# A change to a kernel

A Trainium2 kernel in Tile. Each change is traced through the code before it is run; then its result is given, and at the end why.

## The inputs

From the reference program:

~~~python
D_MODEL = 1024
BATCH = 1
SEQ = 1024
DEPTH = 1
N_MEM = 256
D_MIX = D_MODEL
D_A = D_MIX // 4
D_B = D_MIX // 4
D_C = D_MIX // 2
H_A = 4
H_B = 4
H_C = 4
DH_A = D_A // H_A
DH_B = D_B // H_B
DH_C = D_C // H_C
CHUNK = 128
CONV_B = 31
CONV_C = 4
CONV_F = 3
N_XHEADS = 4
DH_X = D_MODEL // N_XHEADS
D_FF = ((8 * D_MODEL // 3 + 255) // 256) * 256
D_IN = 2 * D_A + 2 * D_B + 2 * D_C + 2 * H_C
RMS_EPS = 1e-6
LN_EPS = 1e-5
CHUNK_2 = 64
D_MIX_2 = D_MODEL
SWA_HEAD_DIM = 64
SWA_HEADS = (D_MIX_2 // 2) // SWA_HEAD_DIM
SWA_KV_HEADS = 2
SWA_WIDTH = SWA_HEADS * SWA_HEAD_DIM
SWA_KV_WIDTH = SWA_KV_HEADS * SWA_HEAD_DIM
WINDOW = 128
WINDOW_CHUNKS = WINDOW // CHUNK_2
HGRN_HEAD_DIM = 128
HGRN_WIDTH = D_MIX_2 - SWA_WIDTH
HGRN_HEADS = HGRN_WIDTH // HGRN_HEAD_DIM
IN_SIZES = (SWA_WIDTH, SWA_KV_WIDTH, SWA_KV_WIDTH,
            HGRN_WIDTH, HGRN_WIDTH, HGRN_WIDTH, HGRN_WIDTH)
D_IN_2 = sum(IN_SIZES)
IN_SPLITS = [int(v) for v in np.cumsum(IN_SIZES)[:-1]]
def setup_inputs(seed=0):
    out = dict(first_inputs(seed))
    for name, value in second_inputs(seed + 1).items():
        if name != "x":
            out[name + "_2"] = value
    return out
def setup_inputs(seed=0):
    import zlib
    import numpy as np
    out = dict(_drawn_inputs(seed))
    spreads = {}
    factors = {'b_igate': 42.587,
     'ln_a_g': 8.0,
     'ln_a_b': 8.0,
     'conv_b_b': 2.668,
     'gn_b_g': 5.74,
     'gn_b_b': 4.96,
     'conv_c_b': 2.8,
     'hn_c_g': 5.831,
     'skip_c': 8.0,
     'norm_x_g': 8.0,
     'norm_mem_g': 8.0,
     'norm_ffn_g': 3.353,
     'conv_f_b': 4.245,
     'sinks_2': 64.0,
     'hgrn_lb_2': 6.256}
    for name, (base, spread) in spreads.items():
        noise = np.random.default_rng([zlib.crc32(name.encode()), seed]).standard_normal(out[name].shape)
        drawn = base * np.exp(spread * noise) if base else spread * noise
        out[name] = __import__('jax').numpy.asarray(drawn.astype(out[name].dtype))
    for name, factor in factors.items():
        out[name] = (out[name] * factor).astype(out[name].dtype)
    return out
~~~

## The kernel

This version passes the check below. Parts that the changes do not touch are left out, as marked.

~~~python
from contextlib import ExitStack, contextmanager
import concourse.bass as bass
import concourse.tile as tile
from concourse import mybir
F32 = mybir.dt.float32
F32R = mybir.dt.float32r
I32 = mybir.dt.int32
U32 = mybir.dt.uint32
AF = mybir.ActivationFunctionType
ALU = mybir.AluOpType
AX = mybir.AxisListType
PSUM = bass.MemoryType.PSUM
DRAM = bass.MemoryType.DRAM
P = 128
T = 512
NK = 8
NFF = 22
RMS_EPS = 1e-6
# ... lines 19 to 21 left out
_COLS = [
    ("norm_mix_g", 8), ("norm_x_g", 8), ("norm_mem_g", 8), ("norm_ffn_g", 8), ("final_g", 8),
    ("g_mix_pre_2", 8), ("g_mix_post_2", 8), ("g_mem_2", 8), ("g_x_pre_2", 8), ("g_x_post_2", 8),
    ("g_ffn_pre_2", 8), ("g_ffn_post_2", 8),
# ... lines 26 to 30 left out
_COFF = {}
# ... lines 32 to 36 left out
class Prog:
    def __init__(self, tc, ins, out, ctx, dbg=None):
        self.tc = tc
        self.nc = tc.nc
        self.I = ins
        self.out = out
        self.ctx = ctx
        self.dbg = dbg or {}
    def setup(self):
        nc, ctx, tc = self.nc, self.ctx, self.tc
        pool = lambda name, bufs, **kw: ctx.enter_context(tc.tile_pool(name=name, bufs=bufs, **kw))
# ... lines 48 to 54 stand in the diff
        self.small = pool("small", 4)
        self.dram = pool("dram", 1, space=DRAM)
        self.psd = pool("psd", 3, space=PSUM)
        self.psm = pool("psm", 3, space=PSUM)
        self.psx = pool("psx", 1, space=PSUM)
        self.psc = pool("psc", 1, space=PSUM)
        self.side = []
        c = self.const
        self.cols = c.tile([P, NCOLS], F32, name="cols")
        nc.sync.dma_start(self.cols, self.I["cols"])
        self.ident = c.tile([P, P], F32, name="ident")
        nc.gpsimd.memset(self.ident, 1.0)
        nc.gpsimd.affine_select(out=self.ident, in_=self.ident, pattern=[[-1, P]],
                                compare_op=ALU.is_equal, fill=0.0, base=0, channel_multiplier=1)
        self.ones_d = c.tile([P, P], F32, name="ones_d")
        nc.gpsimd.memset(self.ones_d, 1.0 / 1024.0)
        self.hD = [[self.dram.tile([P, T], F32, name=f"hD{t}_{d}") for d in range(NK)] for t in range(2)]
        self.kvD = [None, None]
    def col(self, name, i=0, n=1):
        o, _ = _COFF[name]
        return self.cols[:, o + i:o + i + n]
    def mm(self, out, lhsT, rhs, start=True, stop=True):
        self.nc.tensor.matmul(out, lhsT=lhsT, rhs=rhs, start=start, stop=stop)
    @contextmanager
    def hp(self, off=500):
        with self.tc.high_priority(offset=off):
            yield
    def ev(self):
        return self.hp(700)
    def tick(self, n=1, width=2):
        for _ in range(n):
            for g in self.side[:width]:
                try:
                    next(g)
                except StopIteration:
                    self.side.remove(g)
    def drain(self):
        while self.side:
            self.tick()
    def split_into(self, hi, lo, src, scale=None):
        nc = self.nc
        if scale is None:
            nc.scalar.activation(hi, src, AF.Copy)
            nc.vector.tensor_tensor(lo, src, hi.bitcast(F32), ALU.subtract)
        else:
            nc.scalar.activation(hi, src, AF.Copy, scale=scale)
            nc.vector.scalar_tensor_tensor(lo, src, scale, hi.bitcast(F32), ALU.mult, ALU.subtract)
    def blk(self):
        return tuple(self.mp.tile([P, 516], F32R, tag="m", name="blk")[:, :T] for _ in range(2))
    @contextmanager
    def lp(self, off=1200):
        with self.tc.high_priority(offset=-off):
            yield
    def m(self, n=T):
        return self.mp.tile([P, 516], F32, tag="m", name="mt")[:, :n]
    def wload(self, src, n, unit):
        nc = self.nc
        out = []
        with self.ev():
            raw = self.rawp.tile([P, 1024], F32, tag="raw", name="raw")
            nc.sync.dma_start(raw[:, :n], src)
            for o in range(0, n, unit):
                w = min(unit, n - o)
                s = self.wsp.tile([P, 2, 528], F32R, tag="ws", name="ws")
                self.split_into(s[:, 0, :w], s[:, 1, :w], raw[:, o:o + w])
                out.append((s, w))
        return out
    def wblocks(self, src, nk):
        res = []
        for s, w in self.wload(src, nk * P, 512):
            for o in range(0, w, P):
                res.append((s[:, 0, o:o + P], s[:, 1, o:o + P]))
        return res
    def fmm(self, ps, xs, ws):
        n = len(xs)
        for k in range(n):
            xh, xl = xs[k]
            wh, wl = ws[k]
            self.mm(ps, wh, xh, start=(k == 0), stop=False)
            self.mm(ps, wh, xl, start=False, stop=False)
            self.mm(ps, wl, xh, start=False, stop=(k == n - 1))
    def dblock(self, xs, ws, n=T):
        self.tick()
        ps = self.psd.tile([P, T], F32, tag="d", name="psd")[:, :n]
        self.fmm(ps, xs, ws)
        return ps
    def fblock(self, xs, src, n=T):
        return self.dblock(xs, self.wblocks(src, len(xs)), n)
    def xweights(self, src, cw):
        res = []
        for kp in range(4):
            s, _ = self.wload(src[kp], 2 * cw, 2 * cw)[0]
            for j in range(2):
                res.append((s[:, 0, j * cw:(j + 1) * cw], s[:, 1, j * cw:(j + 1) * cw]))
        return res
    def xblock(self, xs, ws, tb, cw):
        self.tick()
        ps = self.psd.tile([P, T], F32, tag="d", name="psd")[:, :cw]
        c = slice(tb * P, (tb + 1) * P)
        for k in range(NK):
            xh, xl = xs[k]
            wh, wl = ws[k]
            self.mm(ps, xh[:, c], wh, start=(k == 0), stop=False)
            self.mm(ps, xl[:, c], wh, start=False, stop=False)
            self.mm(ps, xh[:, c], wl, start=False, stop=(k == NK - 1))
# ... lines 160 to 166 stand in the diff
        for _ in range(3):
            v.scalar_tensor_tensor(t_, r_, -0.5, r_, ALU.mult, ALU.mult)
            v.tensor_tensor(t_, t_, ms, ALU.mult)
            v.scalar_tensor_tensor(r_, t_, 1.5, r_, ALU.add, ALU.mult)
# ... lines 171 to 184 stand in the diff
        nb = n // P
        pc = self.psc.tile([P, T], F32, tag="c", name="pc")
        for i in range(nb):
            self.mm(pc[:, i * P:(i + 1) * P], acc[:, i * P:(i + 1) * P], self.ones_d)
        ms = self.smallt()
        nc.vector.tensor_scalar(ms[:, :nb], pc[:, 0:n:P], eps, None, ALU.add)
        return ms[:, :nb]
    def rms_cols(self, acc, n=T):
        return self.rsqrt(self.mean_cols(acc, n), n // P, "rk")
    def rms_bcast(self, r, n=T):
        R = self.psx.tile([P, T], F32, tag="x", name="R")
        for i in range(n // P):
# ... lines 197 to 207 stand in the diff
    def kv_units(self, layer, gname, wk, wv):
        nc = self.nc
        st = {}
        kD = [self.dram.tile([P, 2, 256], F32, name=f"kD{layer}_{h}") for h in range(4)]
        vD = [self.dram.tile([P, 2, 256], F32, name=f"vD{layer}_{h}") for h in range(4)]
        self.kvD[layer] = (kD, vD)
        def start():
# ... lines 215 to 242 stand in the diff
                R = self.rms_bcast(st["r"], 256)
                st["R"] = self.m(256)
                nc.scalar.activation(st["R"], R, AF.Copy)
            kt = self.hlp.tile([P, 2, 256], F32, tag="hl", name="kst")
            for j in range(2):
                ps = self.fblock(st["xs"], wk[2 * h + j], 256)
# ... lines 249 to 262 stand in the diff
        qs = [[None, None] for _ in range(4)]
        ks = [None] * 4
        pT = [None] * 4
        def q(h, j):
            ps = self.fblock(xs, wq[2 * h + j])
            b = self.blk()
            with self.ev():
                self.split_into(*b, ps, 0.0625)
            qs[h][j] = b
            if j == 1:
                ks[h] = loadsplit(kD[h])
        def S(h):
            kh, kl = ks[h]
            es = []
            for t2 in range(2):
                sc = self.psm.tile([P, 2, 256], F32, tag="m", name="sc")
                for i in range(2):
                    c = slice((2 * t2 + i) * P, (2 * t2 + i + 1) * P)
                    for j in range(2):
                        qh, ql = qs[h][j]
                        k = slice(j * 256, j * 256 + 256)
                        self.mm(sc[:, i], qh[:, c], kh[:, k], start=(j == 0), stop=False)
                        self.mm(sc[:, i], qh[:, c], kl[:, k], start=False, stop=False)
                        self.mm(sc[:, i], ql[:, c], kh[:, k], start=False, stop=(j == 1))
                nm = self.smallt("nm", 4)
                nc.vector.tensor_reduce(nm[:, 0:2], sc, axis=AX.X, op=ALU.max, negate=True)
                e = self.m().rearrange("p (a b) -> p a b", a=2)
                for i in range(2):
                    nc.scalar.activation(e[:, i], sc[:, i], AF.Exp, bias=nm[:, i:i + 1],
                                         accum_out=nm[:, 2 + i:3 + i])
                r = self.smallt("rx", 2)
                nc.vector.reciprocal(r, nm[:, 2:4])
                for i in range(2):
                    nc.vector.tensor_scalar(e[:, i], e[:, i], r[:, i:i + 1], None, ALU.mult)
                es.append(e)
            ess[h] = es
        def TR(h):
            es = ess.pop(h)
            pT[h] = []
            for mb in range(2):
                ps = self.psm.tile([P, T], F32, tag="m", name="pT")
                for tb in range(4):
                    nc.tensor.transpose(ps[:, tb * P:(tb + 1) * P],
                                        es[tb // 2][:, tb % 2, mb * P:(mb + 1) * P], self.ident)
                b = self.blk()
                self.split_into(*b, ps)
                pT[h].append(b)
            ks[h] = loadsplit(vD[h])
        def PV(h):
            vh, vl = ks[h]
            for j in range(2):
                ps = self.psd.tile([P, T], F32, tag="d", name="psd")
                for mb in range(2):
                    ph, pl = pT[h][mb]
                    vs = slice(mb * 256 + j * P, mb * 256 + (j + 1) * P)
                    self.mm(ps, vh[:, vs], ph, start=(mb == 0), stop=False)
                    self.mm(ps, vh[:, vs], pl, start=False, stop=False)
                    self.mm(ps, vl[:, vs], ph, start=False, stop=(mb == 1))
                b = self.blk()
                self.split_into(*b, ps)
                outs.append(b)
        def do(plan):
            for w in plan.split():
                if w[0] == "q":
                    q(int(w[1]), int(w[2]))
                else:
# ... lines 329 to 335 stand in the diff
        acc = self.newacc()
        def step(d):
            hl = self.hload(self.hD[t][d] if src is None else src[t, d])
            ps = self.fblock(xs, w[d])
            y = self.m()
            with self.ev():
                self.nc.vector.tensor_tensor(y, ps, hl, ALU.add)
            self.nc.sync.dma_start(self.hD[t][d], y)
            self.sumsq(acc, y, d == 0)
        return step, acc
    def proj_plain(self, xs, w):
        acc = self.newacc()
        blocks = []
        def step(d):
            ps = self.fblock(xs, w[d])
            y = self.m()
            with self.ev():
                self.nc.scalar.activation(y, ps, AF.Copy)
# ... lines 354 to 372 stand in the diff
                yield
# ... lines 374 to 382 stand in the diff
            if k == 3:
                yield
    def split_y(self, ys):
        out = []
        for y in ys:
            b = self.blk()
# ... lines 389 to 395 stand in the diff
        groups = list(zip(cuts[:-1], cuts[1:]))
# ... lines 397 to 403 stand in the diff
            if layer == 0:
                gb = self.m(T + 2)
                with self.ev():
                    nc.scalar.activation(gb[:, 2:T + 2], ps, AF.Copy)
                if t == 0:
                    nc.gpsimd.memset(gb[:, 0:2], 0.0)
                    nc.gpsimd.tensor_copy(self.halo_f[:, j], gb[:, T:T + 2])
                else:
                    nc.gpsimd.tensor_copy(gb[:, 0:2], self.halo_f[:, j])
                cw = lambda i: self.col("conv_f_w", 3 * j + i)
                nc.vector.tensor_scalar(g, gb[:, 0:T], cw(0), self.col("conv_f_b", j), ALU.mult, ALU.add)
                nc.vector.scalar_tensor_tensor(g, gb[:, 1:T + 1], cw(1), g, ALU.mult, ALU.add)
                nc.vector.scalar_tensor_tensor(g, gb[:, 2:T + 2], cw(2), g, ALU.mult, ALU.add)
# ... lines 417 to 421 left out
        def up_b(t, j, ws, g):
            ps = self.dblock(xs[t], ws)
            with self.ev():
                nc.vector.tensor_tensor(g, g, ps, ALU.mult)
            b = self.blk()
            self.split_into(*b, g)
            gs[t][j] = b
        def up(j, ts):
            ws = self.wblocks(wup[2 * j], NK)
            g = [up_a(t, j, ws) for t in ts]
# ... lines 432 to 442 stand in the diff
                        hl = self.hload(self.hD[t][d])
                        with self.ev():
                            nc.vector.tensor_tensor(ya[t][d], ps, hl, ALU.add)
                    else:
                        with self.ev():
# ... lines 448 to 456 stand in the diff
                for t in range(2):
                    if t == 1:
                        self.drain()
                    for j in range(j0, j1):
                        up(j, [t])
            else:
                for j in range(j0, j1):
                    up(j, [0, 1])
            if gi < last:
# ... lines 466 to 475 stand in the diff
        self.wqkv = [self.m() for _ in range(3)]
        for i in range(3):
            nc.sync.dma_start(self.wqkv[i], I["wqkv"][i])
            self.wqkv[i] = self.wqkv[i].rearrange("p (h e) -> p h e", h=4)
        self.wsT = self.m().rearrange("p (a b) -> p a b", a=4)
        nc.sync.dma_start(self.wsT, I["wsT"])
        nc.gpsimd.affine_select(out=self.wsT, in_=self.wsT, pattern=[[0, 4], [1, P]],
                                compare_op=ALU.is_ge, fill=0.0, base=0, channel_multiplier=-1)
        self.bsb = self.m(256).rearrange("p (a b) -> p a b", a=2)
# ... lines 485 to 489 left out
        nc.gpsimd.affine_select(out=self.maskpos, in_=self.maskpos, pattern=[[1, P]],
                                compare_op=ALU.is_ge, fill=MASKED, base=0, channel_multiplier=-1)
# ... lines 492 to 503 left out
        self.st = [self.m(516), self.m(516)]
    def state(self, h, c):
        o = ((h % 2) * 2 + c % 2) * 129
        return self.st[h // 2][:, o:o + 129]
    def mix1_vgates(self, t, xs):
        nc, I = self.nc, self.I
        ws = self.xweights(I["winv"], 264)
        vg = [self.m(), self.m()]
        st = self.smallt("bst", 24, bufs=2)
        mv = self.smallt("bmv", 8, bufs=2)
        for tb in range(4):
            ps = self.xblock(xs, ws, tb, 264)
# ... lines 516 to 520 left out
            nc.vector.bn_stats(st[:, tb * 6:tb * 6 + 6], v)
            nc.vector.bn_aggr(mv[:, tb * 2:tb * 2 + 2], st[:, tb * 6:tb * 6 + 6])
        ve = self.smallt("ve", 4)
        nc.vector.tensor_scalar(ve, mv[:, 1:8:2], LN_EPS, None, ALU.add)
# ... lines 525 to 534 left out
        nc, I = self.nc, self.I
# ... lines 536 to 553 left out
        nc, I = self.nc, self.I
        ps = self.fblock(xs, I["win1"][4 + b])
# ... lines 556 to 558 left out
        ps = self.fblock(xs, I["win1"][2 + b])
# ... lines 560 to 567 left out
        acc = self.m()
# ... lines 569 to 574 left out
    def mix1_conf2(self, b, acc, ys):
# ... lines 576 to 579 left out
        sq = self.m()
# ... lines 581 to 585 left out
        ve = self.smallt("ve", 8)
# ... lines 587 to 590 left out
        rb = self.m()
        nc.vector.tensor_copy(rb.rearrange("p (a b) -> p a b", b=64), r.unsqueeze(2).to_broadcast([P, 8, 64]))
        R = self.psm.tile([P, T], F32, tag="m", name="R")
# ... lines 594 to 596 left out
        nc.scalar.activation(acc, acc, AF.Silu, bias=self.col("gn_b_b", b), scale=self.col("gn_b_g", b))
        ys[2 + b] = acc
    def mix1_gates(self, t):
# ... lines 600 to 604 left out
        R = lambda: self.m()[0:4]
# ... lines 606 to 610 left out
        nc.scalar.activation(ax, ax, AF.Exp, scale=-1.0)
        nc.scalar.activation(ax, ax, AF.Ln, bias=1.0)
# ... lines 613 to 662 left out
    def mix1_head(self, t, xs, h, G, ys):
        nc, I = self.nc, self.I
        ps = self.fblock(xs, I["win1"][6 + h])
# ... lines 666 to 673 left out
        ps = self.fblock(xs, I["win1"][10 + h])
# ... lines 675 to 677 left out
        return self.mix1_chain(t, h, xc, so, G, ys)
    def mix1_chain(self, t, h, xc, so, G, ys):
        nc = self.nc
        v = nc.vector
        xv = self.m()
        cw = lambda i: self.col("conv_c_w", 4 * h + i)
        nc.scalar.activation(xv, xc[:, 0:T], AF.Identity, scale=cw(0), bias=self.col("conv_c_b", h))
        for i in range(1, 4):
            v.scalar_tensor_tensor(xv, xc[:, i:i + T], cw(i), xv, ALU.mult, ALU.add)
        nc.scalar.activation(xv, xv, AF.Silu)
        pm = lambda: self.psm.tile([P, T], F32, tag="m", name="pm")
        pv = pm()
        for c in range(4):
            self.mm(pv[:, c * P:(c + 1) * P], xc[:, 3 + c * P:3 + (c + 1) * P], self.wqkv[2][:, h])
        va = self.m(516).rearrange("p (c e) -> p c e", c=4)
        nc.scalar.activation(va[:, :, 0:P], pv.rearrange("p (c e) -> p c e", c=4), AF.Copy)
        nc.gpsimd.memset(va[:, :, P:P + 1], 1.0)
        yield
        pq = pm()
        self.mm(pq, self.wqkv[0][:, h], xv)
        qT = self.m()
        nc.scalar.activation(qT, pq, AF.Copy, scale=128.0 ** -0.5)
        pk = pm()
        self.mm(pk, self.wqkv[1][:, h], xv)
        kT = self.m()
        nc.scalar.activation(kT, pk, AF.Copy)
        yield
        pG = pm()
        self.mm(pG, self.ident[0:4, h:h + 1].to_broadcast([4, P]), G["g"])
        W = self.m()
        for c in range(4):
            cs = slice(c * P, (c + 1) * P)
            v.scalar_tensor_tensor(W[:, cs], pG[:, cs], G["a"][:, c, h:h + 1], self.maskpos, ALU.subtract, ALU.max)
        nc.scalar.activation(W, W, AF.Exp, scale=-1.0)
        qw = self.m()
        c0 = 1 if t == 0 else 0
        for c in range(c0, 4):
            cs = slice(c * P, (c + 1) * P)
            nc.scalar.activation(qw[:, cs], pG[:, cs], AF.Exp, bias=G["bc"][:, 0, h, c:c + 1], scale=-1.0)
        v.tensor_tensor(qw[:, c0 * P:], qw[:, c0 * P:], qT[:, c0 * P:], ALU.mult)
        yield
        pS = pm()
        for c in range(4):
            cs = slice(c * P, (c + 1) * P)
# ... lines 722 to 734 stand in the diff
        for c in range(4):
            if c % 2 == 0:
                yield
                pn = pm()
                pu = pm()
            cs = slice(c * P, (c + 1) * P)
            n = pn[:, (c % 2) * 256:(c % 2) * 256 + 129]
            first = t == 0 and c == 0
            self.mm(n, W[:, cs], va[:, c], start=True, stop=first)
            if not first:
# ... lines 745 to 751 stand in the diff
                else:
                    v.scalar_tensor_tensor(Cn, self.C[h], G["bc"][:, 1, h, c:c + 1], u, ALU.mult, ALU.add)
                self.C[h] = Cn
            if c % 2 == 1:
                nc.scalar.activation(ns[:, c - 1:c + 1],
                                     pn.rearrange("p (c e) -> p c e", c=2)[:, :, 0:129], AF.Copy)
                for i in (c - 1, c):
                    v.bn_stats(st[:, 6 * i:6 * i + 6], ns[:, i, 0:P])
                    v.bn_aggr(mv[:, 2 * i:2 * i + 2], st[:, 6 * i:6 * i + 6])
        yield
        dn = self.smallt("hdn", 4, bufs=2)
        nc.scalar.activation(dn, ns[:, :, P], AF.Abs)
        v.tensor_tensor(dn, dn, G["em"][:, :, h], ALU.max)
        v.reciprocal(dn, dn)
        ve = self.smallt("ve", 4)
        v.tensor_tensor(ve, mv[:, 1:8:2], dn, ALU.mult)
        v.tensor_tensor(ve, ve, dn, ALU.mult)
# ... lines 769 to 777 stand in the diff
        for c in range(4):
            nc.tensor.transpose(pT[:, c * P:(c + 1) * P], ns[:, c, 0:P], self.ident)
        v.scalar_tensor_tensor(xv, pT, self.col("hn_c_g", h), xv, ALU.mult, ALU.add)
        v.tensor_tensor(xv, xv, so, ALU.mult)
        ys[4 + h] = xv
    def mix1(self, t, xs, ys, fill, nx):
        def nxt(n=1):
            for _ in range(min(n, len(fill))):
                fill.pop(0)()
        side = self.side
        c0 = self.mix1_conf(t, xs, 0, ys)
        vg = self.mix1_vgates(t, xs)
        G = self.mix1_gates(t)
        side.append(self.mix1_head(t, xs, 0, G, ys))
        nxt()
        c1 = self.mix1_conf(t, xs, 1, ys)
        side.append(self.mix1_head(t, xs, 1, G, ys))
        nxt(2)
        self.mix1_gmlp(t, xs, vg, ys)
        side.append(self.mix1_head(t, xs, 2, G, ys))
        if nx:
            side.insert(0, nx)
        nxt(2)
        side.append(self.mix1_head(t, xs, 3, G, ys))
        nxt()
        side.append(c0)
        side.append(c1)
        while nx in side:
            self.tick()
    def mix2_setup(self):
        nc, tc = self.nc, self.tc
        v = nc.vector
        p = self.const
        self.kf = None
        self.vf = [None, None]
        self.pE = [self.m().rearrange("p (a b) -> p a b", a=2) for _ in range(2)]
        self.pO = [self.m().rearrange("p (a b) -> p a b", a=2) for _ in range(2)]
# ... lines 815 to 817 left out
        self.AT = [self.m(256).rearrange("p (a b) -> p a b", a=4) for _ in range(2)]
# ... lines 819 to 822 left out
        nc.gpsimd.affine_select(out=tri, in_=tri, pattern=[[1, P]], compare_op=ALU.is_ge,
                                fill=0.0, base=0, channel_multiplier=-1)
# ... lines 825 to 832 left out
        o, _ = _COFF["hgrn_lb_2"]
        x0, x1 = self.cols[:, o:o + 4], self.cols[:, o + 4:o + 8]
# ... lines 835 to 846 left out
        self.st = [self.m(516), self.m(516)]
    def mix2_kv(self, t, xs):
        nc, I = self.nc, self.I
# ... lines 850 to 854 left out
        ps = self.fblock(xs, win[4])
        with self.ev():
            nc.scalar.activation(kf[:, P:], ps, AF.Copy)
        ps = self.fblock(xs, win[5])
# ... lines 859 to 867 left out
        nc, I = self.nc, self.I
# ... lines 869 to 878 left out
    def mix2_swa_chain(self, t, pr, qa, kf, ys):
        nc = self.nc
        v = nc.vector
        so, _ = _COFF["sinks_2"]
        y = [self.m() for _ in range(2)]
# ... lines 884 to 886 left out
        po = None
        def softmax(cg, pi):
            n0 = t * 8 + cg * 4 + pi * 2
            kws = [min(3, n0 + j + 1) * 64 for j in range(2)]
            st = self.smallt("sst", 20, bufs=4)
            mx, nm, es, sm, rc = (st[:, 4 * i:4 * i + 4] for i in range(5))
            g3 = lambda a: a.rearrange("p (g j) -> p g j", g=2)
            scs = []
            for g in range(2):
                gp = slice(64 * g, 64 * g + 64)
                sc = self.psm.tile([P, 2, 256], F32, tag="m", name="sc")
                for j in range(2):
                    k1 = P + (n0 - 8 * t + j + 1) * 64
                    self.mm(sc[:, j, 0:kws[j]], qa[cg][gp, 2 * pi + j].rearrange("p a b -> p (a b)"),
# ... lines 901 to 907 left out
                scs.append(sc)
            v.tensor_tensor(g3(mx), g3(mx), sk3, ALU.max)
            v.tensor_scalar(nm, mx, -1.0, None, ALU.mult)
            v.tensor_tensor(g3(es), sk3, g3(mx), ALU.subtract)
# ... lines 912 to 914 left out
            for g in range(2):
                for j in range(2):
                    i = 2 * g + j
                    nc.scalar.activation(pb[j][:, g, offs[j]:offs[j] + kws[j]], scs[g][:, j, 0:kws[j]],
                                         AF.Exp, bias=nm[:, i:i + 1], accum_out=sm[:, i:i + 1])
            nc.scalar.activation(es, es, AF.Exp)
            v.tensor_tensor(rc, sm, es, ALU.add)
            v.reciprocal(rc, rc)
            for g in range(2):
                for j in range(2):
                    i = 2 * g + j
                    e = pb[j][:, g, offs[j]:offs[j] + kws[j]]
                    v.tensor_scalar(e, e, rc[:, i:i + 1], None, ALU.mult)
            pend.append((n0, cg, pi, pb))
        def values():
            nonlocal po
            n0, cg, pi, pb = pend.pop(0)
            if pi == 0:
                po = self.psx.tile([P, 2, 256], F32, tag="x", name="po")
            m = n0 // 2
            parts = [0, 1] if m > 0 else [1]
            for j in range(2):
                pt = self.psm.tile([P, 2, 2, P], F32, tag="m", name="pt")
                for part in parts:
                    for g in range(2):
                        nc.tensor.transpose(pt[:, part, g], pb[j][:, g, part * P:part * P + P], self.ident)
                pT = self.m().rearrange("p (a g b) -> p a g b", a=2, g=2)
                p0 = parts[0]
                nc.scalar.activation(pT[:, p0:], pt[:, p0:], AF.Copy)
                c0 = (2 * pi + j) * 64
                for g in range(2):
                    for part in parts:
                        self.mm(po[64 * g:64 * g + 64, :, c0:c0 + 64],
                                self.vf[(m - 1 + part) // 4][:, (m - 1 + part) % 4, 64 * g:64 * g + 64], pT[:, part, g],
                                start=(part == p0), stop=(part == 1))
            if pi == 1:
                for i in range(2):
                    nc.scalar.activation(y[i][:, cg * 256:cg * 256 + 256], po[:, i], AF.Copy)
        units = [(cg, pi) for cg in range(2) for pi in range(2)]
        for k, u in enumerate(units):
            softmax(*u)
            yield
            if k > 0:
                values()
                yield
        values()
        ys[2 * pr], ys[2 * pr + 1] = y
    def mix2_i(self, t, xs):
        nc, I = self.nc, self.I
        it = [self.m() for _ in range(4)]
        for cb in range(2):
            ws = self.xweights(I["wini2"][cb], 256)
            for tb in range(4):
                ps = self.xblock(xs, ws, tb, 256)
                with self.ev():
                    nc.scalar.activation(it[tb][:, cb * 256:(cb + 1) * 256], ps, AF.Copy)
        return it
    def mix2_head(self, t, xs, h, it, ys):
        nc, I = self.nc, self.I
        v = nc.vector
        win = I["win2"]
        ps = self.fblock(xs, win[10 + h])
# ... lines 977 to 979 left out
        v.tensor_scalar(f, f, self.lb1[:, h:h + 1], self.lb[:, h:h + 1], ALU.mult, ALU.add)
        kf = self.m()
        v.tensor_scalar(kf, f, -1.0, 1.0, ALU.mult, ALU.add)
        nc.scalar.activation(f, f, AF.Ln)
        b = self.m()
        v.tensor_tensor_scan(b, self.e01, f, 0.0, ALU.mult, ALU.add)
        ps = self.fblock(xs, win[6 + h])
# ... lines 987 to 989 left out
        ps = self.fblock(xs, win[14 + h])
# ... lines 991 to 994 left out
    def mix2_chain(self, t, h, f, kf, b, q, sg, it, ys):
# ... lines 996 to 1005 left out
        nc.scalar.activation(bm, bm, AF.Exp, scale=-1.0)
        v.scalar_tensor_tensor(q1, q, qscale, q1, ALU.mult, ALU.mult)
        v.tensor_tensor(bm, kf, bm, ALU.mult)
        k2 = bm
# ... lines 1010 to 1013 left out
        nc.scalar.activation(bl, bl, AF.Exp, scale=-1.0)
# ... lines 1015 to 1025 left out
        kt = bl
        nc.scalar.activation(kt, pk, AF.Copy)
        pA = pm()
        for c in range(8):
            hp = 64 * (c % 2)
            cs = slice(c * 64, c * 64 + 64)
# ... lines 1032 to 1036 left out
        po = pm()
        pus = [pm(), pm()]
        ih = [x[:, h * P:(h + 1) * P] for x in it]
        for c in range(8):
            hp = 64 * (c % 2)
            ps_ = slice(hp, hp + 64)
            o = po[ps_, (c // 2) * P:(c // 2 + 1) * P]
            first = t == 0 and c == 0
# ... lines 1045 to 1056 left out
        on = q1
# ... lines 1058 to 1063 left out
        for i in range(4):
            v.tensor_scalar(on[:, i * P:(i + 1) * P], po[:, i * P:(i + 1) * P], r[:, i:i + 1], None, ALU.mult)
        yield
        pT = pm()
        for i in range(4):
            nc.tensor.transpose(pT[:, i * P:(i + 1) * P], on[:, i * P:(i + 1) * P], self.ident)
        v.scalar_tensor_tensor(sg, pT, self.col("hgrn_onorm_2"), sg, ALU.mult, ALU.mult)
        ys[4 + h] = sg
    def mix2(self, t, xs, ys, nx):
        side = self.side
        self.mix2_kv(t, xs)
        side.append(self.mix2_swa(t, xs, 0, ys))
        it = self.mix2_i(t, xs)
        side.append(self.mix2_head(t, xs, 0, it, ys))
        side.append(self.mix2_swa(t, xs, 1, ys))
        for h in range(1, 4):
            if h == 2 and nx:
                side.insert(0, nx)
            side.append(self.mix2_head(t, xs, h, it, ys))
        while nx in side:
            self.tick()
    def dump(self, name, t, blocks):
        if name in self.dbg:
            for d, y in enumerate(blocks):
                self.nc.sync.dma_start(self.dbg[name][t, d], y)
    def dumpD(self, name, t):
        if name in self.dbg:
            for d in range(NK):
                y = self.hload(self.hD[t][d])
                self.nc.sync.dma_start(self.dbg[name][t, d], y)
    def norm_x(self, t, out):
        acc = self.newacc()
        for d in range(NK):
            with self.hp():
                y = self.m()
                self.nc.sync.dma_start(y, self.I["xT"][t, d])
                self.sumsq(acc, y, d == 0)
            if d == 3:
                yield
        yield
        with self.hp():
            R = self.rms_bcast(self.rms_cols(acc))
        yield
        for k in range(NK):
            with self.hp():
                x = self.hload(self.I["xT"][t, k])
            self.norm_split1(x, "norm_mix_g", k, R, out)
            if k == 3:
                yield
    def run(self):
# ... lines 1114 to 1160 stand in the diff
        n = str(layer + 1)
        gx, gf = (("norm_x_g", "norm_ffn_g"), ("g_x_pre_2", "g_ffn_pre_2"))[layer]
        wo, wq, wxo = I["wout" + n], I["wxq" + n], I["wxo" + n]
        def proj(t, xs, w, src, gpost, gnext, out):
            if layer == 0:
                step, acc = self.proj_res(t, xs, w, src)
                return step, lambda: self.norm_xn(t, acc, gnext, out)
            step, acc, blocks = self.proj_plain(xs, w)
            return step, lambda: self.post_norm(t, blocks, acc, gpost, then=(gnext, out))
        def steps(p, r):
# ... lines 1171 to 1174 left out
        while any(y is None for y in ys[0]):
            self.tick()
# ... lines 1177 to 1179 left out
        while any(y is None for y in ys[1]):
            self.tick()
        self.dump("ys" + n, 1, ys[1])
        o1, e1 = proj(1, self.split_y(ys[1]), wo, I["xT"], "g_mix_post_2", gx, xx[1])
        self.side.append(e0())
        lead = (3, 6)[layer]
        steps(o1, range(lead))
        self.drain()
        self.dumpD("h1" if layer == 0 else "h4", 0)
        c0, x0 = self.xattn(layer, xx[0], wq)
        if layer == 0:
# ... lines 1191 to 1199 left out
            self.side.append(e1())
            c0("q21 T1 q30 S2 P1 q31 T2")
        else:
# ... lines 1203 to 1206 left out
            self.side.append(e1())
            c0("q10 S0 q11 T0 q20 S1 P0 q21 T1 q30 S2 P1 q31 T2")
        self.drain()
        self.dumpD("h1" if layer == 0 else "h4", 1)
        c1, x1 = self.xattn(layer, xx[1], wq)
# ... lines 1212 to 1238 left out
        self.drain()
# ... lines 1240 to 1242 left out
def _prep(inp):
# ... lines 1244 to 1253 left out
    def dn(w):
# ... lines 1255 to 1313 left out
    off, _ = _COFF["gate_b"]
# ... lines 1315 to 1338 left out
~~~

## The check

Each version is built for the chip and then run in the instruction-level simulator with its race detector on. The run must end, and the outputs must be finite and agree with the reference within bounds. A version can fail by a data race, a semaphore race, a deadlock, NaN or inf, wrong values, a read of memory that it has not written, or a refusal by the build. The simulator fills memory that was never written with NaN and refuses most reads of bytes that still belong to an earlier tile. Tile gives a tile its slot at its first write; tiles of one tag take their slots in the order in which the code first writes them, while other ready work may be reordered; a deadlock over slots is found when the kernel is built. The race detector takes semaphore waits and drains, with what follows from them, as order. Queue order serves between TensorE's matmuls and transposes, except in the row-tile case below; on another engine it does not order a compute instruction's write after an earlier compute instruction's read, whatever the distance. It also counts as data races, when nothing orders them, two engines on one PSUM bank and 32-partition quadrant, reads included; two matmuls from different row tiles of one tiling mode into one bank and quadrant; and two Pool instructions in which different Q7 cores both read or both write the same 16 partitions, the cores being counted from each operand's start partition. A wait on an engine's compute instruction covers its earlier compute instructions. Most reads of SBUF or PSUM bytes last written under another tensor's name are refused, padding included.

## Change 1, to the kernel above

~~~diff
--- before.py
+++ after.py
@@ -48,7 +48,7 @@
         self.const = pool("const", 1)
         self.rawp = pool("rawp", 2)
         self.wsp = pool("wsp", 6)
-        self.mp = pool("mp", 69)
+        self.mp = pool("mp", 70)
         self.ybp = pool("ybp", 2)
         self.hlp = pool("hlp", 4)
         self.tp = pool("tp", 2)
@@ -160,7 +160,7 @@
         return ps
     def rsqrt(self, ms, n, tag="rs"):
         v = self.nc.vector
-        r = self.small.tile([P, 8], F32, tag=tag, name="rs", bufs=6)
+        r = self.small.tile([P, 8], F32, tag=tag, name="rs", bufs=8 if tag == "rk" else 6)
         t = self.small.tile([P, 8], F32, tag="rt", name="rt", bufs=3)
         r_, t_ = r[:, :n], t[:, :n]
         v.tensor_scalar(r_.bitcast(I32), ms.bitcast(I32), -0.5, RSQRT_SEED, ALU.mult, ALU.add)
@@ -171,14 +171,14 @@
         return r_
     def smallt(self, tag="sm", n=8, bufs=None):
         return self.small.tile([P, n], F32, tag=f"{tag}{n}", name=tag, **({"bufs": bufs} if bufs else {}))
-    def sumsq(self, acc, src, first):
+    def sumsq(self, acc, src, first, scale=1.0):
         nc = self.nc
         n = src.shape[-1]
         if first:
-            nc.scalar.activation(acc[:, :n], src, AF.Square)
+            nc.scalar.activation(acc[:, :n], src, AF.Square, scale=scale)
         else:
             sq = self.tp.tile([P, T], F32, tag="sq", name="sq")
-            nc.scalar.activation(sq[:, :n], src, AF.Square)
+            nc.scalar.activation(sq[:, :n], src, AF.Square, scale=scale)
             nc.vector.tensor_tensor(acc[:, :n], acc[:, :n], sq[:, :n], ALU.add)
     def mean_cols(self, acc, n=T, eps=RMS_EPS):
         nc = self.nc
@@ -197,11 +197,12 @@
             self.mm(R[:, i * P:(i + 1) * P], r[:, i:i + 1].to_broadcast([P, P]), self.ident)
         return R[:, :n]
     def newacc(self):
-        return self.tp.tile([P, T], F32, tag="acc", name="acc")
+        return self.m()
     def norm_split1(self, src, gname, k, R, out):
         with self.hp():
             y = self.tp.tile([P, T], F32, tag="yn", name="yn")
-            self.nc.vector.scalar_tensor_tensor(y, src, self.col(gname, k), R, ALU.mult, ALU.mult)
+            g = self.col(gname, k) if isinstance(gname, str) else gname
+            self.nc.vector.scalar_tensor_tensor(y, src, g, R, ALU.mult, ALU.mult)
             b = self.blk()
             self.split_into(*b, y)
             out.append(b)
@@ -215,28 +216,30 @@
             with self.hp():
                 acc = self.newacc()
                 xs = []
+                ms = []
                 for k2 in range(4):
                     m = self.m()
                     nc.sync.dma_start(m, self.I[f"memT{layer + 1}"][:, k2 * T:(k2 + 1) * T])
+                    ms.append(m)
                     b = self.blk()
                     for j in range(2):
                         c = slice(j * 256, j * 256 + 256)
-                        y = self.tp.tile([P, T], F32, tag="yn", name="yn")[:, :256]
-                        nc.vector.tensor_scalar(y, m[:, c], self.col(gname, 2 * k2 + j), None, ALU.mult)
-                        self.split_into(b[0][:, c], b[1][:, c], y)
+                        self.split_into(b[0][:, c], b[1][:, c], m[:, c], self.col(gname, 2 * k2 + j))
                         xs.append((b[0][:, c], b[1][:, c]))
-                        self.sumsq(acc, m[:, c], len(xs) == 1)
+                for k2 in range(4):
+                    self.sumsq(acc, ms[k2], k2 == 0)
+                nc.vector.tensor_tensor(acc[:, 0:256], acc[:, 0:256], acc[:, 256:T], ALU.add)
                 r = self.rms_cols(acc, 256)
                 st["xs"], st["r"] = xs, r
         def vunit(h):
-            if not st:
-                start()
             vt = self.hlp.tile([P, 2, 256], F32, tag="hl", name="vst")
             ws = self.xweights(wv[h], 256)
             for mb in range(2):
                 ps = self.xblock(st["xs"], ws, mb, 256)
                 with self.ev():
-                    nc.scalar.activation(vt[:, mb], ps, AF.Copy, scale=st["r"][:, mb:mb + 1])
+                    nc.scalar.activation(vt[:, mb], ps, AF.Copy, scale=st["r"][:, mb:mb + 1] if layer else 1.0)
+                if layer == 0:
+                    nc.scalar.activation(vt[:, mb], vt[:, mb], AF.Copy, scale=st["r"][:, mb:mb + 1])
             nc.sync.dma_start(vD[h], vt)
         def kunit(h):
             if "R" not in st:
@@ -249,14 +252,15 @@
                 with self.ev():
                     nc.vector.tensor_tensor(kt[:, j], ps, st["R"], ALU.mult)
             nc.sync.dma_start(kD[h], kt)
-        return [lambda h=h: vunit(h) for h in range(4)] + [lambda h=h: kunit(h) for h in range(4)]
+        return ([start] + [lambda h=h: vunit(h) for h in range(4)]
+                + [lambda h=h: kunit(h) for h in range(4)])
     def xattn(self, layer, xs, wq):
         nc = self.nc
         kD, vD = self.kvD[layer]
         outs = []
         ess = {}
         def loadsplit(d):
-            st = self.hload(d)
+            st = self.hload(d.rearrange("p a b -> p (a b)"))
             b = self.blk()
             self.split_into(*b, st)
             return b
@@ -329,7 +333,7 @@
                     {"S": S, "T": TR, "P": PV}[w[0]](int(w[1]))
         return do, outs
     def hload(self, src):
-        hl = self.hlp.tile([P, T], F32, tag="hl", name="hl")
+        hl = self.hlp.tile([P, T], F32, tag="hl", name="hl")[:, :src.shape[-1]]
         self.nc.sync.dma_start(hl, src)
         return hl
     def proj_res(self, t, xs, w, src=None):
@@ -354,19 +358,21 @@
             self.sumsq(acc, y, d == 0)
             blocks.append(y)
         return step, acc, blocks
-    def post_norm(self, t, blocks, acc, gname, last=False, then=None):
+    def post_norm(self, t, blocks, acc, gname, then=None, last=None):
         nc = self.nc
+        c = last or slice(0, T)
+        n = c.stop - c.start
         with self.hp():
-            R = self.rms_bcast(self.rms_cols(acc))
+            R = self.rms_bcast(self.rms_cols(acc[:, c], n), n)
         yield
         acc2 = None if last else self.newacc()
         for d in range(NK):
             with self.hp():
-                hl = self.hload(self.hD[t][d])
-                y = blocks[d]
+                hl = self.hload(self.hD[t][d][:, c])
+                y = blocks[d][:, c]
                 nc.vector.scalar_tensor_tensor(y, y, self.col(gname, d), R, ALU.mult, ALU.mult)
                 nc.vector.tensor_tensor(y, y, hl, ALU.add)
-                nc.sync.dma_start(self.out[t, d] if last else self.hD[t][d], y)
+                nc.sync.dma_start(self.out[t, d][:, c] if last else self.hD[t][d], y)
                 if not last:
                     self.sumsq(acc2, y, d == 0)
             if d == 3:
@@ -374,9 +380,9 @@
         yield
         if then:
             yield from self.norm_xn(t, acc2, *then)
-    def norm_xn(self, t, acc, gname, out):
+    def norm_xn(self, t, acc, gname, out, r=None):
         with self.hp():
-            R = self.rms_bcast(self.rms_cols(acc))
+            R = self.rms_bcast(r[0] if r else self.rms_cols(acc))
         yield
         for k in range(NK):
             self.norm_split1(self.hload(self.hD[t][k]), gname, k, R, out)
@@ -389,7 +395,7 @@
             self.split_into(*b, y)
             out.append(b)
         return out
-    def ffn(self, layer, xs0, xs1, cuts, post):
+    def ffn(self, layer, xs0, xs1, cuts, parts, post):
         nc = self.nc
         I = self.I
         wup, wdn = (I["wup1"], I["wdn1"]) if layer == 0 else (I["wup2"], I["wdn2"])
@@ -397,7 +403,8 @@
         xs = [xs0, xs1]
         ya = [[None] * NK for _ in range(2)]
         gs = [{}, {}]
-        acc = [self.newacc(), self.newacc()]
+        acc = [None, None]
+        accg = [None, None]
         def up_a(t, j, ws):
             ps = self.dblock(xs[t], ws)
             g = self.m()
@@ -432,11 +439,11 @@
             ws = self.wblocks(wup[2 * j + 1], NK)
             for t in ts:
                 up_b(t, j, ws, g[t - ts[0]])
-        def down(gi, d, ts):
+        def down(gi, d, ts, c=slice(0, T)):
             j0, j1 = groups[gi]
             ws = self.wblocks(wdn[d][:, j0 * P:j1 * P], j1 - j0)
             for t in ts:
-                ps = self.dblock([gs[t][j] for j in range(j0, j1)], ws)
+                ps = self.dblock([(gs[t][j][0][:, c], gs[t][j][1][:, c]) for j in range(j0, j1)], ws, c.stop - c.start)
                 if gi == 0:
                     ya[t][d] = self.m()
                     if layer == 0:
@@ -448,9 +455,14 @@
                             nc.scalar.activation(ya[t][d], ps, AF.Copy)
                 else:
                     with self.ev():
-                        nc.vector.tensor_tensor(ya[t][d], ya[t][d], ps, ALU.add)
+                        nc.vector.tensor_tensor(ya[t][d][:, c], ya[t][d][:, c], ps, ALU.add)
                 if gi == len(groups) - 1:
-                    self.sumsq(acc[t], ya[t][d], d == 0)
+                    if acc[t] is None:
+                        acc[t] = self.newacc()
+                        accg[t] = self.newacc() if layer == 0 else None
+                    self.sumsq(acc[t][:, c], ya[t][d][:, c], d == 0)
+                    if layer == 0:
+                        self.sumsq(accg[t], ya[t][d], d == 0, self.col("final_g", d))
         last = len(groups) - 1
         for gi, (j0, j1) in enumerate(groups):
             if gi == 0:
@@ -466,10 +478,10 @@
                 for d in range(NK):
                     down(gi, d, [0, 1])
             else:
-                for t in range(2):
+                for t, c in parts:
                     for d in range(NK):
-                        down(gi, d, [t])
-                    self.side.append(post(t, ya[t], acc[t]))
+                        down(gi, d, [t], c)
+                    self.side.append(post(t, ya[t], acc[t], accg[t], c))
     def mix1_setup(self):
         nc, tc, I = self.nc, self.tc, self.I
         p = self.const
@@ -722,13 +734,11 @@
             self.mm(pS[:, cs], kT[:, cs], qT[:, cs])
         v.tensor_tensor(W, W, pS, ALU.mult)
         pk2 = pm()
+        kt = self.m()
         for c in range(4):
-            self.mm(pk2[:, c * P:(c + 1) * P], xv[:, c * P:(c + 1) * P], self.wqkv[1][:, h])
-        kt = self.m()
-        nc.scalar.activation(kt, pk2, AF.Copy)
-        vw = self.m(516).rearrange("p (c e) -> p c e", c=4)
-        for c in range(4):
-            nc.scalar.activation(vw[:, c], va[:, c], AF.Copy, scale=G["wg"][:, c, h:h + 1])
+            cs = slice(c * P, (c + 1) * P)
+            nc.tensor.transpose(pk2[:, cs], kT[:, cs], self.ident)
+            nc.scalar.activation(kt[:, cs], pk2[:, cs], AF.Copy, scale=G["wg"][:, c, h:h + 1])
         st = self.smallt("hst", 24, bufs=2)
         mv = self.smallt("hmv", 8, bufs=2)
         ns = self.m(516).rearrange("p (c e) -> p c e", c=4)
@@ -745,7 +755,7 @@
                 self.mm(n, qw[:, cs], self.C[h], start=False, stop=True)
             if not (t == 1 and c == 3):
                 u = pu[:, (c % 2) * 256:(c % 2) * 256 + 129]
-                self.mm(u, kt[:, cs], vw[:, c])
+                self.mm(u, kt[:, cs], va[:, c])
                 Cn = self.state(h, c)
                 if first:
                     v.tensor_copy(Cn, u)
@@ -769,9 +779,9 @@
         v.tensor_scalar(ve, ve, LN_EPS, None, ALU.add)
         r = self.rsqrt(ve, 4)
         v.tensor_tensor(dn, dn, r, ALU.mult)
+        v.scalar_tensor_tensor(ve, mv[:, 0:8:2], -1.0, dn, ALU.mult, ALU.mult)
         for c in range(4):
-            v.tensor_scalar(ns[:, c, 0:P], ns[:, c, 0:P], mv[:, 2 * c:2 * c + 1], dn[:, c:c + 1],
-                            ALU.subtract, ALU.mult)
+            nc.scalar.activation(ns[:, c, 0:P], ns[:, c, 0:P], AF.Identity, scale=dn[:, c:c + 1], bias=ve[:, c:c + 1])
         nc.scalar.activation(xv, xv, AF.Copy, scale=self.col("skip_c", h))
         yield
         pT = pm()
@@ -1114,47 +1124,68 @@
         I = self.I
         self.setup()
         self.halo_f = self.const.tile([P, NFF, 2], F32, name="halo_f")
+        self.gg = self.const.tile([P, NK], F32, name="gg")
+        self.nc.vector.tensor_tensor(self.gg, self.col("final_g", 0, NK), self.col("g_mix_pre_2", 0, NK), ALU.mult)
         ys = [[None] * 8 for _ in range(2)]
         kv0 = self.kv_units(0, "norm_mem_g", I["wxk1"], I["wxv1"])
         kv1 = self.kv_units(1, "g_mem_2", I["wxk2"], I["wxv2"])
-        for u in kv0[:4]:
+        xs = [[], []]
+        self.side.append(self.norm_x(0, xs[0]))
+        kv0[0]()
+        for u in kv0[1:6]:
             u()
-        xs = [[], []]
-        for _ in self.norm_x(0, xs[0]):
-            pass
+        self.drain()
         self.mix1_setup()
-        fill = kv0[4:] + kv1
+        fill = kv0[6:] + kv1
         self.mix1(0, xs[0], ys[0], fill, self.norm_x(1, xs[1]))
         self.mix1(1, xs[1], ys[1], fill, None)
         assert not fill
         x0, x1 = self.oxo(0, ys)
         x2 = [[], []]
-        def post(t, ya, acc):
+        rb = []
+        def post(t, ya, acc, accg, c):
             nc = self.nc
+            v = nc.vector
             with self.hp():
-                R = self.rms_bcast(self.rms_cols(acc))
+                m1 = self.mean_cols(acc)
+                m2 = self.mean_cols(accg, eps=0.0)
+                i1 = self.smallt("i1", 4, bufs=2)
+                v.reciprocal(i1, m1)
+                v.tensor_tensor(m2, m2, i1, ALU.mult)
+                v.tensor_scalar(m2, m2, RMS_EPS, None, ALU.add)
+                r1 = self.rsqrt(m1, 4, "rk")
+                r2 = self.rsqrt(m2, 4, "rk")
+            if t == 0:
+                with self.hp():
+                    v.tensor_tensor(r2, r2, r1, ALU.mult)
+                    R = self.rms_bcast(r2)
+                yield
+                for d in range(NK):
+                    self.norm_split1(ya[d], self.gg[:, d:d + 1], d, R, x2[t])
+                    if d == 3:
+                        yield
+            else:
+                rb.append(r2)
             yield
-            acc2 = self.newacc()
+            R = self.rms_bcast(r1)
             for d in range(NK):
-                with self.hp():
-                    nc.vector.scalar_tensor_tensor(ya[d], ya[d], self.col("final_g", d), R, ALU.mult, ALU.mult)
-                    nc.sync.dma_start(self.hD[t][d], ya[d])
-                    self.sumsq(acc2, ya[d], d == 0)
+                v.scalar_tensor_tensor(ya[d], ya[d], self.col("final_g", d), R, ALU.mult, ALU.mult)
+                nc.sync.dma_start(self.hD[t][d], ya[d])
                 if d == 3:
                     yield
             self.dump("h3", t, ya)
-            yield
-            yield from self.norm_xn(t, acc2, "g_mix_pre_2", x2[t])
-        self.ffn(0, x0, x1, [0, 2, 6, 10, 14, 18, 22], post)
+        whole = [(0, slice(0, T)), (1, slice(0, T))]
+        self.ffn(0, x0, x1, [0, 2, 6, 10, 14, 18, 22], whole, post)
         ys = [[None] * 8 for _ in range(2)]
         self.mix2_setup()
-        b = self.side.pop()
-        self.drain()
-        self.mix2(0, x2[0], ys[0], b)
+        while len(x2[0]) < NK:
+            self.tick()
+        self.mix2(0, x2[0], ys[0], self.norm_xn(1, None, "g_mix_pre_2", x2[1], rb))
         self.mix2(1, x2[1], ys[1], None)
         x0, x1 = self.oxo(1, ys)
-        self.ffn(1, x0, x1, [0, 4, 8, 12, 16, 19, 22],
-                 lambda t, ya, acc: self.post_norm(t, ya, acc, "g_ffn_post_2", last=True))
+        parts = [(0, slice(0, T)), (1, slice(0, 256)), (1, slice(256, T))]
+        self.ffn(1, x0, x1, [0, 4, 7, 10, 14, 18, 22], parts,
+                 lambda t, ya, acc, accg, c: self.post_norm(t, ya, acc, "g_ffn_post_2", last=c))
         self.drain()
     def oxo(self, layer, ys):
         I = self.I
~~~

### Trace

1. Hunks in order.
- a. `mp` goes from 69 to 70 slots, tag "m", `[P, 516]` fp32.
- b. `rsqrt`: tag "rk" gets 8 buffers.
- c. `sumsq` gains a `scale` on Square.
- d. `newacc` comes from `mp`, no longer from `tp` tag "acc"; `norm_split1` accepts a column AP.
- e. kv `start`: the gain moves into `split_into`, `sumsq` runs on whole `m` tiles, and the halves of `acc` are added.
- f. `vunit`: the call to `start` is removed; layer 0 scales `vt` in a second activation.
- g. The unit list gains `start`; `loadsplit` flattens `d`; `hload` slices by width.
- h. `post_norm` takes a column slice; `norm_xn` takes `r`.
- i. `ffn`: `parts`, lazy `acc` and `accg`, sliced `down`.
- j. `mix1_chain`: `kt` comes from transposes of `kT` into `pk2` (pool `psm`), scaled by `G["wg"]`; `vw` is removed.
- k. `u` uses `va`.
- l. The head norm moves to ScalarE with `ve` as bias.
- m. `run`: new `gg`, new order of units, new `post`, new cuts and parts.

2. Space (a, b, d). One more `mp` slot is 516×4 = 2064 bytes a partition; two more "rk" slots are 64 bytes; `gg` is 32 and "i14" is small. The two "acc" slots of `tp`, 2×2048 = 4096 bytes, go away. The net SBUF use falls. PSUM stays at 3+3+1+1 = 8 banks.

3. Slot pressure on "m". The old budget was 69 slots plus 2 separate accumulators; the new one is 70 with the accumulators inside. `accg` adds two tiles at the end of `ffn` layer 0, `ms` holds four tiles through `start`, and `vw` frees one per chain. The peak cannot be counted, because many allocating lines are left out. A slot deadlock at build stays open as a possibility only.

4. kv `start` (e). `m` for k2 holds feature blocks 2·k2 and 2·k2+1 for 256 tokens. `sumsq` over k2 = 0..3 leaves the even blocks in columns 0..255 and the odd blocks in 256..511; the add folds them into 0..255, which `rms_cols(acc, 256)` reads. `split_into` with a pointer scale issues `activation(hi, src, AF.Copy, scale=scale)`; the old `vunit` and `vw` lines used Copy with a pointer scale, and the Trainium skill page "ScalarE: Activation LUTs" allows a per-partition scale operand. `lo` is `src*scale - hi`. The values match.

5. Unit order (f, g, m). Each list now has 9 entries. `kv0[0]` is `start`; `kv0[1:6]` are four v units and k unit 0; `fill` is 3 + 9 = 12 units. Each `mix1` call pops 1+2+2+1 = 6, so two calls empty it and `assert not fill` holds. The first call pops k1, k2, k3, then `start`, v0 and v1 of layer 1, so `st["xs"]` exists before any v unit reads it.

6. The single `psx` bank. `norm_x(0)` advances one step per `xblock` tick. Tick 3 makes `R`, ticks 4 and 5 issue its eight readers, tick 6 ends the generator; the v units supply 8 ticks. `kunit(0)` then allocates the next `R` after all readers of the first were traced. No cycle arises there.

7. The transposes and evacuations (j). `pk2 = pm()` is `[P, T]` fp32: 512×4 = 2048 bytes, exactly one bank, all 128 partitions. The loop by hand:
- c=0: TensorE writes columns 0..127; ScalarE reads columns 0..127.
- c=1: TensorE writes columns 128..255; ScalarE reads them.
- c=3: TensorE writes 384..511; ScalarE reads them.
Can the transpose of c=1 run while ScalarE reads c=0? The columns are disjoint but the bank and all four quadrants are the same. The Trainium skill page "PSUM — Partial Sum Buffer" states that two engines on one bank and quadrant collide even at different addresses. Tile serializes any same-bank pair of two engines within one tensor, and all eight accesses are to the tensor `pk2`. The transpose of c+1 therefore waits on the activation of c. All four transposes use 128 rows, so no row tiles are involved. The suspicion closes on `pk2 = pm()` being one tile.

8. Values in (j, k). `kT` is `wk.T @ xv`, laid out [feature, token]; its transposed chunk is [token, feature], which the removed matmul produced. `u` sums over tokens `kt[s,e]·wg[s]·va[s,f]`; `wg` is per token, that is per partition of both `kt` and `va`, so moving it is exact, the ones column included. `kt[:, cs]` is written before `self.mm(u, kt[:, cs], va[:, c])`. No explicit wait leaves with `vw`.

9. Head norm (l). The old result was (x − mean)·dn; the new one is dn·x + (−mean·dn). `ve` is overwritten after `rsqrt` has read it three times; these are accesses to one tile, tracked by Tile. `mv[:, 0:8:2]` holds the means written by `bn_aggr`. The cancellation costs fp32 rounding only.

10. New `post` for layer 0 (m). With h = y·g·r1, mean(h²) = r1²·mean((y·g)²) = m2/m1, since m1 includes eps and r1² = 1/m1. `accg` holds Square(g·y), `m2` is taken with `eps=0.0`, multiplied by `i1`, and gets eps added. For t=0, x2 = y·gg·r1·r2, as required. `m1` and `m2` are two of four "sm8" slots. The two `pc` tiles take the one `psc` bank in turn. For t=1, `rb[0]` is r2 alone, and `norm_xn` applies it to `hD[1]`, which already carries r1.

11. Trace order around `mix2`. post(0) is appended after the eight `down` calls of t=0; the eight ticks of t=1 run it through its yields (after R, d=3, plain, d=3, end), so `x2[0]` is full and `hD[0]` written. The `while` loop then makes no tick. post(1) is first in `side`; `mix2_kv` gives at least 2 ticks and `mix2_i` 8, while post(1) needs 3. Its `hD[1]` stores and `rb.append` are traced before `nx` is inserted at h == 2. Does its `R` meet `po` in `psx`? post(1) makes `R` on tick 2, inside `mix2_kv`, and its last readers come on tick 3; the swa chain reaches `values()` only after two `softmax` steps. The old code kept post(1) out of its drain, and the new `R` is released before `po`. In-place scaling of `ya[d]` follows its `norm_split1` read on the same tile.

12. Column parts (h, i). In layer 1, t=1, the first part writes `acc[1][:, 0:256]` at d=0 and the second writes 256..511 at its own d=0; `acc[:, :n]` inside `sumsq` is relative to the slice. `rms_cols(acc[:, c], 256)` gives two columns, `R` is 256 wide, and `hload` matches. Both halves of `out[1, d]` are written. Earlier groups use the whole slice, so `ya` is fully written. With `last` unset, `c` is the whole range. The cuts give groups of at most 4 blocks, 512 columns, one `ws` slot. `kD` flattened is 512 wide, equal to `hl`.

13. Weighing. No step shows a certain fault. The slot count of "m" and the reordered `psx` use rest partly on omitted lines. The riskiest new access is the alternating TensorE write and ScalarE read in the `pk2` bank, closed by `pk2 = pm()` making all accesses part of one tile that Tile serializes. The forecast is a pass.

Verdict before the run: it passes the check (chance of passing: 66 in 100).

### Result

The version deadlocked.

~~~text
DeadlockException: Deadlock detected!
Tile hl_13738 (needed by I-13739, InstDMACopy from kernel.py::337) is waiting for a slot of tag 'hl' (without tag= or offset=, a tile's tag is its name) of pool 'hlp' (bufs=4); all of that tag's slots are held by hl_13647, hl_13655, hl_13663, hl_13671.
Tile R_13578 (needed by I-13579, InstMatmult from kernel.py::77) is waiting for a slot of tag 'x' of pool 'psx' (bufs=1); all of that tag's slots are held by po_13528.
Tile sc_13775 (needed by I-13776, InstMatmult from kernel.py::77) is waiting for a slot of tag 'm' of pool 'psm' (bufs=3); all of that tag's slots are held by pt_13679, pt_13690, sc_13771.
Tile psd_13930 (needed by I-13931, InstMatmult from kernel.py::77) is waiting for a slot of tag 'd' of pool 'psd' (bufs=3); all of that tag's slots are held by psd_13703, psd_13793, psd_13857.
Tile ws_14116 (needed by I-14117, InstActivation from kernel.py::97) is waiting for a slot of tag 'ws' (without tag= or offset=, a tile's tag is its name) of pool 'wsp' (bufs=6); all of that tag's slots are held by ws_13892, ws_13895, ws_13959, ws_13962, ws_14018, ws_14021.
Tile raw_14277 (needed by I-14278, InstDMACopy from kernel.py::115) is waiting for a slot of tag 'raw' (without tag= or offset=, a tile's tag is its name) of pool 'rawp' (bufs=2); all of that tag's slots are held by raw_14114, raw_14180.
If the tiles on a line above must be live at the same time, raise bufs= for their tag or give some of them another tag.
  line 1366, in kernel: nc = _build(arrays)
  line 1358, in _build: with tile.TileContext(nc) as tc:
~~~

## Trying a fix

`R_13578` waits for the one `psx` slot, held by `po_13528`; four `hl` tiles, `norm_xn`'s loads for k=0..3, wait on that `R`. Traced order: `values()` opens `po` at pi=0; `norm_xn` makes `R`; its next step traces `norm_split1`, whose `blk` tiles take tag "m"; then `values()` at pi=1 traces `pt_13679` and `pt_13690`. Their `pT` is also tag "m", first written after those `blk` tiles, which need `R`. So `po` cannot finish: an ordering cycle, hence no line for `mp`. Replacing `nx` by a bare `norm_xn(..., rb)` set this off; step 11 checked only post(1)'s `R`. One repair is to let this `R` coexist with `po`. A `psd` slot does so at any tick alignment; an extra yield would depend on alignment, and `psm` is likely fuller.

~~~diff
--- before.py
+++ after.py
@@ -192,6 +192,9 @@
     def rms_cols(self, acc, n=T):
         return self.rsqrt(self.mean_cols(acc, n), n // P, "rk")
-    def rms_bcast(self, r, n=T):
-        R = self.psx.tile([P, T], F32, tag="x", name="R")
+    def rms_bcast(self, r, n=T, beside_po=False):
+        if beside_po:
+            R = self.psd.tile([P, T], F32, tag="d", name="R")
+        else:
+            R = self.psx.tile([P, T], F32, tag="x", name="R")
         for i in range(n // P):
             self.mm(R[:, i * P:(i + 1) * P], r[:, i:i + 1].to_broadcast([P, P]), self.ident)
@@ -383,5 +386,5 @@
     def norm_xn(self, t, acc, gname, out, r=None):
         with self.hp():
-            R = self.rms_bcast(r[0] if r else self.rms_cols(acc))
+            R = self.rms_bcast(r[0] if r else self.rms_cols(acc), T, r is not None)
         yield
         for k in range(NK):
~~~

`R` no longer waits for `po`, so the `blk` tiles are written, `pT` follows and `po` closes. PSUM stays at eight banks of the same shape. During the eight splits `R` holds one of three `psd` slots, leaving two for projections, whose printed evacuations follow directly. Remaining risks are a left-out place that keeps several `psd` tiles, and the "m" count or a later fault that the deadlock hid. A pass is more likely than not. Chance of passing: 73 in 100.

The patched version passed the check.

The run confirms that the order of events at `norm_xn` was the fault and that moving its `R` to `psd` cures it; the patched version was not run on a chip. The patch gives up one `psd` slot for projections while that `R` lives. The forecast's "printed evacuations follow directly" is not right: the projections traced between that `R` and its last readers are those of `mix2_head`, whose evacuations stand on left-out lines, so this was a guess, which the pass supports.

## Why change 1 failed

The deciding rule is the check's statement on Tile: tiles of one tag are first written in code order, so a free slot of "m" does not help a tile whose predecessors in that tag cannot be written.

`po` in `psx` also stands in the first kernel. There `nx` was the old `post`: the readers of its first `R` scaled `ya[d]` in place and opened no "m" tile before `pT`, and the `R` of its `norm_xn` came only three resumes later.

On a chip. The build stops while the instructions are being ordered, so no program exists and nothing reaches a chip.

The trace in hindsight. Step 11 asked "Does its `R` meet `po` in `psx`?" only for post(1) and closed with "the new `R` is released before `po`". It assumed that this was the only new `R` inside `mix2`. No step ran the ticks of the new `nx`, whose first action is `self.rms_bcast(r[0] ...)`; step 10 checked `norm_xn` for values only. Counting the yields of `mix2_swa_chain` against the three printed `fblock` calls of `mix2_head` puts `po` open at `side.insert(0, nx)`, and `blk()` and `m()` both print `tag="m"`.

Step 6 miscounted: `norm_x` ends on tick 5, with its last four readers, not on tick 6; its conclusion holds. Step 9 miscounted too: `rsqrt` reads `ve` four times, once for the seed and once in each of three passes; its conclusion holds. Step 13's "No step shows a certain fault" followed from the gap. The "m" slot pressure of step 3 is not this fault: the message lists no wait for a slot of `mp`, and the patched version keeps 70 slots.

To carry over. When a change alters a generator that is interleaved with others, tick through every allocation it makes in a tag whose slots may all be held, such as a one-slot PSUM tag, and see which tiles hold them then. Check whether a holder still needs a new tile of a tag in which the waiting tile's consumers are written first.
